# A change to a kernel

A Trainium2 kernel in raw Bass. Each change is traced through the code before it is run; then its result is given, and at the end why.

## The inputs

From the reference program:

~~~python
D_MODEL = 1024
BATCH = 1
SEQ = 256
DEPTH = 2
CHUNK = 64
N_META = 16
Q_BLOCK = 128
N_MIXERS = 2
MLA_HEADS = 16
MLA_Q_RANK = 384
MLA_KV_RANK = 256
MLA_NOPE = 64
MLA_ROPE = 32
MLA_V = 64
MLA_QK = MLA_NOPE + MLA_ROPE
ROPE_THETA = 10000.0
GLA_HEADS = 4
GLA_DK = D_MODEL // 2 // GLA_HEADS
GLA_DV = D_MODEL // GLA_HEADS
GLA_GATE_RANK = 16
GLA_TAU = 16.0
N_GROUPS = 4
EXPERTS_PER_GROUP = 8
N_EXPERTS = N_GROUPS * EXPERTS_PER_GROUP
TOP_K = 2
D_EXPERT = 256
EPS = 1e-6
N_MLA_LAYERS = (DEPTH + 1) // 2
N_GLA_LAYERS = DEPTH // 2
MLA_IN = MLA_Q_RANK + MLA_KV_RANK + MLA_ROPE
GLA_NK = GLA_HEADS * GLA_DK
GLA_NV = GLA_HEADS * GLA_DV
GLA_IN = 2 * GLA_NK + GLA_NV + GLA_GATE_RANK + GLA_NV
kernel_name = "hybrid_mla_gla_hmoe_streaming"
_drawn_inputs = setup_inputs
def setup_inputs(seed: int = 0) -> dict:
    key = jax.random.key(seed)
    ks = iter(jax.random.split(key, 40))
    f32 = jnp.float32
    def dense(shape, fan_in):
        return jax.random.normal(next(ks), shape, f32) * (fan_in ** -0.5)
    def gain(shape):
        return 1.0 + 0.01 * jax.random.normal(next(ks), shape, f32)
    def bias(shape, s):
        return s * jax.random.normal(next(ks), shape, f32)
    nm, ng = N_MLA_LAYERS, N_GLA_LAYERS
    return {
        "x": jax.random.normal(next(ks), (BATCH, SEQ, D_MODEL), f32),
        "meta_tokens": jax.random.normal(next(ks), (N_META, D_MODEL), f32),
        "norm_mix": gain((DEPTH, D_MODEL)),
        "norm_ffn": gain((DEPTH, D_MODEL)),
        "mla_w_in": dense((nm, D_MODEL, MLA_IN), D_MODEL),
        "mla_g_q": gain((nm, MLA_Q_RANK)),
        "mla_w_uq": dense((nm, MLA_Q_RANK, MLA_HEADS * MLA_QK), MLA_Q_RANK),
        "mla_g_kv": gain((nm, MLA_KV_RANK)),
        "mla_w_ukv": dense((nm, MLA_KV_RANK, MLA_HEADS * (MLA_NOPE + MLA_V)), MLA_KV_RANK),
        "mla_g_qn": gain((nm, MLA_QK)),
        "mla_g_kn": gain((nm, MLA_QK)),
        "mla_w_o": dense((nm, MLA_HEADS * MLA_V, D_MODEL), MLA_HEADS * MLA_V),
        "gla_w_in": dense((ng, D_MODEL, GLA_IN), D_MODEL),
        "gla_w_gate_up": dense((ng, GLA_GATE_RANK, GLA_NK), GLA_GATE_RANK),
        "gla_b_gate": bias((ng, GLA_NK), 0.1),
        "gla_g_out": gain((ng, GLA_DV)),
        "gla_w_o": dense((ng, GLA_NV, D_MODEL), GLA_NV),
        "moe_w_rg": dense((DEPTH, D_MODEL, N_GROUPS), D_MODEL),
        "moe_b_rg": bias((DEPTH, N_GROUPS), 0.01),
        "moe_w_re": dense((DEPTH, D_MODEL, N_EXPERTS), D_MODEL),
        "moe_b_re": bias((DEPTH, N_EXPERTS), 0.01),
        "moe_w_gate": dense((DEPTH, N_EXPERTS, D_MODEL, D_EXPERT), D_MODEL),
        "moe_w_up": dense((DEPTH, N_EXPERTS, D_MODEL, D_EXPERT), D_MODEL),
        "moe_w_down": dense((DEPTH, N_EXPERTS, D_EXPERT, D_MODEL), D_EXPERT),
    }
def setup_inputs(seed=0):
    import zlib
    import numpy as np
    out = dict(_drawn_inputs(seed))
    spreads = {}
    factors = {'mla_g_q': 5.239,
     'mla_g_kn': 3.108,
     'gla_g_out': 81.321,
     'moe_b_re': 3.875,
     'moe_b_rg': 2.756}
    for name, (base, spread) in spreads.items():
        noise = np.random.default_rng([zlib.crc32(name.encode()), seed]).standard_normal(out[name].shape)
        drawn = base * np.exp(spread * noise) if base else spread * noise
        out[name] = __import__('jax').numpy.asarray(drawn.astype(out[name].dtype))
    for name, factor in factors.items():
        out[name] = (out[name] * factor).astype(out[name].dtype)
    return out
~~~

## The kernel

This version passes the check below. Parts that the changes do not touch are left out, as marked.

~~~python
from contextlib import ExitStack
import numpy as np
import concourse.bass as bass
from concourse import mybir
F32 = mybir.dt.float32
BF16 = mybir.dt.bfloat16
I32 = mybir.dt.int32
ALU = mybir.AluOpType
ACT = mybir.ActivationFunctionType
AX = mybir.AxisListType
P = 128
D = 1024
KD = D // P
SEQ, META = 256, 16
POS = META + SEQ
CHUNK = 64
COL = [META, META + P, 0]
WID = [P, P, META]
QUAD = 32
EPS = 1e-6
HEADS, NOPE, ROPE, VD = 16, 64, 32, 64
MH = HEADS // 4
QK = NOPE + ROPE
# ... lines 24 to 27 left out
GH, GDK, GDV, GRANK, TAU = 4, 128, 256, 16, 16.0
SUB = 32
NSUB = SEQ // SUB
NG, EPG, NE, FE = 4, 8, 32, 256
SLOTS = 32
GE = 4
# ... lines 34 to 39 stand in the diff
    parts, at, w = [], {}, 0
    def put(name, a):
        nonlocal w
        full = np.zeros((P, a.shape[1]), np.float32)
        full[:a.shape[0]] = a
        parts.append(full)
        at[name] = (w, w + a.shape[1])
        w += a.shape[1]
    pr = np.arange(P)
    put("ident", np.eye(P))
    put("before", (pr[:, None] < pr[None, :]).astype(np.float32))
    put("ones", np.ones((P, POS)))
    put("slot", np.tile(np.arange(SLOTS) - OFF, (P, 1)))
    put("first", np.tile(np.arange(NE, 0, -1), (P, 1)))
    valid = np.ones((P, 3))
    valid[META:, 2] = 0
    put("valid", valid)
    col = np.arange(POS)
    put("causal", np.concatenate([(col[None, :] <= (COL[i] + pr)[:, None]) for i in (0, 1)], 1))
    half = ROPE // 2
    inv = 1.0 / (np.float32(10000.0) ** (np.arange(half, dtype=np.float32) / np.float32(half)))
    pos = np.stack([COL[0] + pr, COL[1] + pr, np.minimum(pr % QUAD, META - 1)], 1).astype(np.float32)
    ang = (pos[:, :, None] * inv.astype(np.float32)).astype(np.float32)
    cos, sin = np.cos(ang), np.sin(ang)
    put("cos", np.concatenate([cos, cos], 2).reshape(P, -1))
    put("sin", np.concatenate([sin, sin], 2).reshape(P, -1))
    cid = np.where(col < META, 0, 1 + (col - META) // CHUNK)
    rows = np.zeros((2, MASK_ROWS, POS), np.float32)
    for m in range(MASK_ROWS):
        rows[0, m] = cid == 2 * m + 1
        rows[1, m] = np.where(cid == 2 * m + 2, -BIG, 0.0)
    return np.ascontiguousarray(np.concatenate(parts, 1), dtype=np.float32), rows, at
class Links:
    def __init__(self, eng, sem):
        self.eng, self.sem, self.n = eng, sem, 0
    def __call__(self, ins):
        self.n += 1
        ins.then_inc(self.sem, 1)
        self.eng.wait_ge(self.sem, self.n)
# ... lines 79 to 81 left out
def build(nc, a, out, ctx):
    def sb(name, shape, dt=F32):
        return ctx.enter_context(nc.sbuf_tensor(name, shape, dt))
    def sem(name):
        return ctx.enter_context(nc.semaphore(name))
    _, _, at = constants()
    CW = max(e for _, e in at.values())
    cst = sb("cst", [P, CW])
    def c(name):
        return cst[:, at[name][0]:at[name][1]]
    ident, before, ones = c("ident"), c("before"), c("ones")
    h = sb("h", [P, 3, D])
    xn = sb("xn", [P, 3, KD, P])
# ... lines 95 to 101 stand in the diff
    ring, arena = mem[:, 0:3 * PART], mem[:, 3 * PART:3 * PART + ARENA]
    keep = mem[:, 3 * PART + ARENA:]
    gn = sb("gn", [P, 4, KD])
    flag = sb("flag", [1, 2], I32)
    marker = sb("marker", [1, 2])
# ... lines 107 to 122 left out
    def take(*shape, kept=False):
        n = int(np.prod(shape))
        whole, end = (keep, SHARED) if kept else (arena, ARENA)
        assert top[kept] + n <= end, (top[kept], n)
        v = whole[:, top[kept]:top[kept] + n]
        top[kept] += n
        if len(shape) == 2:
            v = v.rearrange("p (a b) -> p a b", a=shape[0])
        if len(shape) == 3:
            v = v.rearrange("p (a b c) -> p a b c", a=shape[0], b=shape[1])
        return v
    L = take(3, NG + NE, kept=True)
    E5 = take(3, NG + 1, kept=True)
    le, s1, s2, sel = (take(3, NE, kept=True) for _ in range(4))
    rm, gates = take(3, NE + GE, kept=True), take(3, NE + GE, kept=True)
    mg, m1, m2, pm, w1, w2 = (take(3, kept=True) for _ in range(6))
    g4 = take(3, NG, kept=True)
    most = take(1, kept=True)
# ... lines 141 to 149 stand in the diff
    top[0] = 0
    vt = take(3, HEADS, VD)
    qT, kT = take(HEADS, POS), take(HEADS, POS)
    zst, zrs = take(3, 2), take(3, 2)
    junk = take(QR + KVR)
    kr, krs = take(3, ROPE), take(3)
    tcq, tsq, tck, tsk = (take(3, ROPE) for _ in range(4))
    early = take(2 * QK + 7)
    gqk = early[:, 0:2 * QK].rearrange("p (m f) -> p m f", m=2)
    gcol, gc5 = early[:, 2 * QK:2 * QK + 2], early[:, 2 * QK + 2:]
    gprod = take(1)
    qst, kst, scl, krst = (take(3, HEADS) for _ in range(4))
    mx, rs, nb, ri = ([take(2), take(2)] for _ in range(4))
    mmx, mri = take(MH), take(MH)
    mp = take(MH, META)
    mpT = take(HEADS, META)
    att_top = top[0]
    cT = take(5, POS)
    rp = take(2, HEADS * ROPE)
    rpp = hflat[:, 0:4 * HEADS * ROPE].rearrange("p (i m n) -> p i m n", i=2, m=2)
    top[0] = att_top
    PR = COL[1] + POS
    prob = [take(PR), take(PR)]
    pT = [take(3 * P), take(3 * P)]
    pM = [take(SEQ), take(SEQ)]
# ... lines 175 to 185 left out
    gqT = take(GH, SEQ)
    gkT = take(GH, POS)
    ga, gb, gt = take(GH, POS), take(GH, POS), take(GH, POS)
    gv = take(3, GH * GDV)
    gr = take(2, D)
    gk = [take(GH, POS) for _ in range(3)]
    glr = take(POS)
    gos, gor = take(2, GH), take(2, GH)
    attM = take(GH, SEQ)
    gtq = gt[:, :, 0:SEQ]
    blocks = gb[:, :, META:POS].rearrange("p g (s j) -> p g s j", s=NSUB)
    ref = blocks[:, :, :, SUB // 2 - 1:SUB // 2]
    gsq = xflat[:, 2 * GH * POS:2 * GH * POS + GDV]
    att = xflat[:, 0:2 * GH * POS].rearrange("p (t g s) -> p t g s", t=2, g=GH)
    attT = [w.rearrange("p a b -> p (a b)")[:, o:o + 3 * P] for w in (ga, gt) for o in (0, 3 * P)]
    gyT = hT[:, :, META:]
    ps = ctx.enter_context(nc.psum_tensor("ps", [P, 8, 512], F32))
    names = """in_h in_c in_small in_moe in_rows w_z w_q w_kv w_mo w_gqk w_gv w_gr w_go
        act_link dve_link pool_link zeroed consts
        m_squares rstd_ok xn_act xn_dve xn_pool xn_turned hT_ok
        z_done z_rstd z_kr z_scaled c_turned cT_ok
        a_job a_act a_dve q_squared k_squared q_sums k_sums k_rstd q_ready k_ready q_roped k_roped
        mq_s mq_dif mq_exp mq_p mq_t mq_c
        s_done s_shift p_exp p_scaled p_turned pt_act pt_dve pv_done o_copied mo_done mo_add
# ... lines 210 to 216 stand in the diff
     m_squares, rstd_ok, xn_act, xn_dve, xn_pool, xn_turned, hT_ok,
     z_done, z_rstd, z_kr, z_scaled, c_turned, cT_ok,
     a_job, a_act, a_dve, q_squared, k_squared, q_sums, k_sums, k_rstd, q_ready, k_ready, q_roped, k_roped,
     mq_s, mq_dif, mq_exp, mq_p, mq_t, mq_c,
     s_done, s_shift, p_exp, p_scaled, p_turned, pt_act, pt_dve, pv_done, o_copied, mo_done, mo_add,
# ... lines 222 to 228 stand in the diff
            self.rows = sem(f"{tag}_rows")
            self.rows_in = sem(f"{tag}_rows_in")
# ... lines 231 to 236 stand in the diff
            self.hid_c = sem(f"{tag}_hid_c")
            self.ya, self.yd = sem(f"{tag}_ya"), sem(f"{tag}_yd")
            self.comb = sem(f"{tag}_comb")
            self.add = sem(f"{tag}_add")
            self.seen = sem(f"{tag}_seen")
    FAST = GroupSems("fast")
    OVER = [GroupSems(f"over{l}") for l in range(2)]
    landed = [sem(f"landed{i}") for i in range(NSLOT)]
    over_landed = [[sem(f"over{l}_landed{i}") for i in range(3)] for l in range(2)]
# ... lines 246 to 253 left out
    NT = [3, 2]
    COMB0 = [0, 2 * NT[0] * GROUPS]
    ADD0 = [0, 2 * NT[0] * GROUPS + 1]
# ... lines 257 to 259 left out
    H_DONE = [{0: (in_h, 48), 1: (in_h, 48), 2: (in_h, 48)}, {2: (mo_add, 4), 0: (mo_add, 6), 1: (mo_add, 8)},
              {0: (moe_done, 1), 1: (moe_done, 1), 2: (moe_done, 1)}, {0: (go_add, 2), 1: (go_add, 4)}]
# ... lines 262 to 266 left out
    wkv = ring[:, o_kv:o_kv + 2 * HEADS * (NOPE + VD)].rearrange("p (k n) -> p k n", k=2)
    o_cq = o_kv + 2 * HEADS * (NOPE + VD)
    cq = [ring[:, o_cq + i * 5 * P:o_cq + (i + 1) * 5 * P].rearrange("p (k q) -> p k q", k=5) for i in range(3)]
    assert o_sq + QW <= o_q and o_cq + 15 * P <= 2 * PART
# ... lines 271 to 277 stand in the diff
        before_l = sum(place(0, q) == place(l, p) for q in range(PARTS)) if l else 0
        return landed[place(l, p)], 16 * (before_l + p // NSLOT + 1)
    VO = 2 * GH * GDK
    LRO = VO + GH * GDV
# ... lines 282 to 314 left out
    def overflow(eng, l):
        eng.wait_ge(flag_ok, l + 1)
        return eng.value_load(flag[0:1, l:l + 1], min_val=0, max_val=1) != 0
    @block.sync
    def _(sp):
        sp.dma_start(h[:, 0, :], a["x"][0, 0:P, :]).then_inc(in_h, 16)
        sp.dma_start(h[:, 1, :], a["x"][0, P:SEQ, :]).then_inc(in_h, 16)
        sp.wait_ge(zeroed, 1)
        sp.dma_start(h[0:META, 2, :], a["meta_tokens"]).then_inc(in_h, 16)
        sp.dma_start(cst[:, :], a["const"]).then_inc(in_c, 16)
        sp.dma_start(gn[:, :, :], a["gains"]).then_inc(in_small, 16)
        sp.dma_start(early, a["early"]).then_inc(in_small, 16)
        sp.dma_start(wz, a["mla_w_in"][0].rearrange("(p k) n -> p k n", k=KD)).then_inc(w_z, 16)
        sp.dma_start(wq, a["mla_w_uq"][0].rearrange("(p k) n -> p k n", k=3)).then_inc(w_q, 16)
        sp.dma_start(wkv, a["mla_w_ukv"][0].rearrange("(p k) n -> p k n", k=2)).then_inc(w_kv, 16)
        for m, t in ((0, qT), (1, kT)):
            for r in range(MASK_ROWS):
                sp.dma_start(t[QK + r:QK + r + 1, :, :],
                             a["mask_rows"][m, r:r + 1].unsqueeze(1).to_broadcast([1, HEADS, POS])).then_inc(in_rows, 16)
        sp.dma_start(wmo, a["mla_o"].rearrange("p (k n) -> p k n", k=KD)).then_inc(w_mo, 16)
        sp.dma_start(late[:, :], a["late"]).then_inc(in_moe, 16)
        sp.dma_start(wgu[0:GRANK, :], a["gla_w_gate_up"][0]).then_inc(in_moe, 16)
        def load(l, g, t, slot, done):
            src = a["experts"][l, :, t]
            if isinstance(g, int):
# ... lines 340 to 346 stand in the diff
                load(l, p // 3, p % 3, place(l, p), landing(l, p)[0])
            for p in range(NSLOT, PARTS):
                sp.wait_ge(FAST.read, PARTS * l + p - NSLOT + 1)
                load(l, p // 3, p % 3, place(l, p), landing(l, p)[0])
            with sp.If(overflow(sp, l)):
                K = OVER[l]
                sp.wait_ge(FAST.read, PARTS * (l + 1))
                with sp.Fori(0, ROUNDS) as r:
                    with sp.Fori(0, GROUPS) as g:
                        for t in range(3):
# ... lines 357 to 362 stand in the diff
        for i, (slot, done) in enumerate(((0, w_gqk), (1, w_gv), (2, w_gr))):
            sp.wait_ge(FAST.read, PARTS - 3 + i)
            sp.dma_start(SLOT[slot], a["gla_parts"][i]).then_inc(done, 16)
# ... lines 366 to 375 stand in the diff
        def meta_scaled(n):
            pool.wait_ge(rstd_ok, rstd_count(n, 0))
            pool.tensor_scalar(xn[:, 2], h[:, 2, :].rearrange("p (q k) -> p k q", k=KD), rstd[:, 2:3], None,
                               ALU.mult).then_inc(xn_pool, 1)
# ... lines 380 to 391 left out
        def queries_turned(i):
            x, half = q_sb[i][:, :, NOPE:QK], ROPE // 2
# ... lines 394 to 397 left out
            pool.tensor_tensor(x[:, :, 0:half], ra[:, :, 0:half], rb_[:, :, half:], ALU.subtract)
            pool.tensor_tensor(x[:, :, half:], ra[:, :, half:], rb_[:, :, 0:half], ALU.add).then_inc(q_roped, 1)
# ... lines 400 to 417 left out
        pool.wait_ge(moe_done, 1)
# ... lines 419 to 431 left out
    def _(pe):
# ... lines 433 to 436 left out
        def turn(i, src):
            for k in range(KD):
                R = WID[i]
# ... lines 440 to 442 left out
        def mixer_out(l, w, done, ready):
            n = 2 * l + 1
            for i in range(2):
                for sem_, v in ready[i]:
                    pe.wait_ge(sem_, v)
                for b in range(2):
# ... lines 449 to 455 left out
                    mm.then_inc(done, 1)
            pe.wait_ge(hT_ok, NB[n] + NORM_TILES[n] - 1)
            pe.wait_ge(in_moe, 32)
            c0 = COL[2] if NT[l] == 3 else META
# ... lines 460 to 475 left out
        def mla():
# ... lines 477 to 492 left out
            def latents_turned(i):
                pe.wait_ge(z_scaled, i + 1)
                R = WID[i]
# ... lines 496 to 503 left out
            for j, (kind, i, n, _) in enumerate(AJOBS):
# ... lines 505 to 522 left out
                else:
# ... lines 524 to 529 left out
                    src = (q_sb if kind == "tq" else k_sb)[i]
# ... lines 531 to 555 left out
            def values(hp):
                pair = (2 * hp, 2 * hp + 1)
                pe.wait_ge(pt_dve, 2 * hp + 2)
                pe.wait_ge(pt_act, 2 * hp + 2)
                if hp >= 2:
                    pe.wait_ge(o_copied, hp - 1)
                dst = [ps[VD * m:VD * m + VD, 6 + hp % 2, :] for m in range(2)]
                for m, hd in enumerate(pair):
                    pe.matmul(dst[m][:, 0:META], vt[:, 2, hd, :], mpT[:, hd, :], start=True, stop=True)
                for m, hd in enumerate(pair):
                    pe.matmul(dst[m][:, META:POS], vt[:, 2, hd, :], pM[m], start=True, stop=False)
                for m, hd in enumerate(pair):
                    pe.matmul(dst[m][:, META:POS], vt[:, 0, hd, :], pT[m][:, 0:2 * P], start=False, stop=False)
                for m, hd in enumerate(pair):
                    mm = pe.matmul(dst[m][:, COL[1]:POS], vt[:, 1, hd, :], pT[m][:, 2 * P:3 * P], start=False, stop=True)
                mm.then_inc(pv_done, 1)
# ... lines 572 to 584 left out
            for hp in range(HEADS // 2):
                for hd in (2 * hp, 2 * hp + 1):
# ... lines 587 to 589 left out
                    if hp and hd % 2 == 0:
                        values(hp - 1)
            values(HEADS // 2 - 1)
            pe.wait_ge(w_mo, 16)
            pe.wait_ge(o_copied, HEADS // 2)
            meta_product(4, oT, range(KD), wmo, D // 4).then_inc(mo_done, 4)
            mixer_out(0, wmo, mo_done, [[], []])
        def moe(l):
            nt = NT[l]
            for m, i in enumerate(ORDER[2 * l + 1]):
# ... lines 600 to 603 left out
                mm = pe.transpose(ps[0:WID[i], 6, (NG + NE) * i:(NG + NE) * (i + 1)],
                                  lgT[0:NG + NE, COL[i]:COL[i] + WID[i]], ident[0:NG + NE, 0:NG + NE])
            mm.then_inc(lg_turned, 1)
            pe.wait_ge(sel_ok, l + 1)
            for i in range(nt):
                for j in range(i + 1):
                    mm = pe.matmul(ps[:, 7, NE * i:NE * (i + 1)], before01 if j == i else ones01, sel01[:, j, :],
                                   start=j == 0, stop=j == i)
            mm.then_inc(rank_done, 1)
            for j in range(nt):
# ... lines 614 to 671 stand in the diff
                kind, n, _, bank = JOBS[j]
                if before_me[j] is not None:
                    pe.wait_ge(*emptied[before_me[j]])
                b = ps[:, bank, :]
                if kind == "a":
                    if n == 0:
                        pe.wait_ge(*emptied[0])
                    mm = pe.matmul(b[:, 0:POS], wgu[0:GRANK, n * GDK:(n + 1) * GDK], glr[0:GRANK, :], start=True, stop=True)
                elif kind in ("lr", "q", "k"):
# ... lines 681 to 683 left out
                    c0 = META if kind == "q" else 0
                    for k in range(KD):
                        w = wlr[:, k, :] if kind == "lr" else wqk[:, k, o:o + GDK]
                        mm = pe.matmul(b[0:w.shape[1], 0:POS - c0], w, hT[:, k, c0:POS], start=k == 0, stop=k == KD - 1)
                elif kind == "v" and n == 4:
                    mm = meta_product(bank, hT, range(KD), wv, GDV)
                else:
# ... lines 691 to 694 left out
                    for k in range(KD):
                        mm = pe.matmul(b[0:WID[i], :], hT[:, k, COL[i]:COL[i] + WID[i]],
# ... lines 697 to 716 left out
            for g in range(GH):
                pe.transpose(ps[:, 2 * g, 0:P], att[:, 0, g, META:META + P], ident)
                pe.transpose(ps[:, 2 * g, P:2 * P], att[:, 1, g, META:META + P], ident)
                pe.transpose(ps[:, 2 * g, 2 * P:3 * P], att[:, 1, g, META + P:POS], ident)
# ... lines 721 to 725 left out
            for t in range(2):
                for g in range(GH):
                    dst = ps[:, 2 * t + g // 2, (g % 2) * GDV:(g % 2 + 1) * GDV]
                    cols = slice(g * GDV, (g + 1) * GDV)
                    pe.matmul(dst, attM[:, g, t * P:(t + 1) * P], gv[:, 2, cols], start=True, stop=False)
# ... lines 731 to 749 left out
    def _(act):
# ... lines 751 to 772 left out
        def mla():
# ... lines 774 to 793 left out
            def copies(i):
                H = HEADS if i < 2 else MH
                act.wait_ge(z_done, 3)
                W = 512 if i < 2 else MH * QK
                for n, j in enumerate(ajobs("q", i)):
                    act.wait_ge(a_job, j + 1)
                    act.copy(flat(q_sb[i])[:, n * W:(n + 1) * W], ps[:, abank(j), 0:W]).then_inc(a_act, 1)
# ... lines 801 to 820 left out
            def turned(i):
                for n, j in enumerate(ajobs("tq", i)):
                    act.wait_ge(a_job, j + 1)
                    src = ps[0:QK, abank(j), :].rearrange("p (h t) -> p h t", h=4)
                    if i < 2:
                        ins = act.copy(qT[0:QK, 4 * n:4 * n + 4, COL[i]:COL[i] + P], src)
                    else:
                        ins = act.copy(qT[0:QK, :, 0:META].rearrange("p (j s) t -> p s j t", j=4),
                                       src.rearrange("p s (j t) -> p s j t", j=4)[:, :, :, 0:META])
# ... lines 830 to 834 left out
            turned(0)
            scales([1, 2], [0, 1, 2])
            turned(1)
            turned(2)
            def exps(hd):
# ... lines 840 to 842 left out
                for i, o, n in ((0, 0, COL[1]), (1, COL[1], POS)):
# ... lines 844 to 847 left out
            def meta_weights(hd):
# ... lines 849 to 851 left out
                act.copy(pM[hd % 2][0:META, :], ps[0:META, 3 + 2 * (hd % 2), 0:SEQ]).then_inc(pt_act, 1)
            def heads_out(hp):
                act.wait_ge(pv_done, hp + 1)
                act.copy(oT[:, hp, :], ps[:, 6 + hp % 2, 0:POS]).then_inc(o_copied, 1)
# ... lines 856 to 868 left out
        def moe(l):
            n = 2 * l + 1
            c0 = 0 if NT[l] == 3 else META
# ... lines 872 to 875 left out
                    scaled(i)
            for m, (bank, lo, hi) in enumerate(((5, c0, COL[1]), (7, COL[1], POS))):
                act.wait_ge(lg_done, 2 * l + m + 1)
                act.copy(lgT[0:NG + NE, lo:hi], ps[0:NG + NE, bank, 0:hi - lo]).then_inc(lg_copied, 1)
# ... lines 880 to 900 stand in the diff
                act.wait_ge(g_job, j + 1)
                b = ps[:, bank, :]
                if kind == "lr":
                    ins = act.copy(glr[0:GRANK, :], b[0:GRANK, 0:POS])
                elif kind == "q":
                    ins = act.mul(gqT[:, n, :], b[:, 0:SEQ], GDK ** -0.5)
                elif kind == "k":
                    ins = act.copy(gkT[:, n, :], b[:, 0:POS])
                elif kind == "r":
                    ins = act.activation(gr[:, n // 2, (n % 2) * 512:(n % 2 + 1) * 512], b, ACT.Silu)
                elif n == 4:
                    for g in range(GH):
                        ins = act.copy(gv[0:META, 2, g * GDV:(g + 1) * GDV], b[QUAD * g:QUAD * g + META, 0:GDV])
                else:
                    i, hb = divmod(n, 2)
                    ins = act.copy(gv[0:WID[i], i, hb * 512:(hb + 1) * 512], b[0:WID[i], :])
# ... lines 917 to 938 left out
            for g in range(GH):
                act.wait_ge(g_attT, g + 1)
                act.copy(attM[0:META, g, :], ps[0:META, 2 * g + 1, 0:SEQ]).then_inc(g_aT_act, 1)
# ... lines 942 to 964 left out
    def _(dve):
        link = Links(dve, dve_link)
        TT, TS, STT = dve.tensor_tensor, dve.tensor_scalar, dve.scalar_tensor_tensor
        def gained(n, i):
            dve.wait_ge(xn_turned, NB[n] + ORDER[n].index(i) + 1)
            cols = slice(COL[i], COL[i] + WID[i])
# ... lines 971 to 978 left out
        def mixer_added(l, done, done0, added):
            n = 2 * l + 1
            for i in range(2):
                for b in range(2):
# ... lines 983 to 985 left out
                    dve.wait_ge(done, done0 + 2 * i + b + 1)
                    hh = h[:, i, b * 512:(b + 1) * 512]
                    TT(hh, hh, ps[:, 2 * i + b, :], ALU.add).then_inc(added, 1)
            gained(n, 1)
        def norm(n):
# ... lines 991 to 993 left out
            dve.tensor_reduce(ssq[:, 2:3], v, AX.X, ALU.add).then_inc(m_squares, 1)
# ... lines 995 to 1002 left out
        def mla():
# ... lines 1004 to 1012 left out
            for i in range(3):
# ... lines 1014 to 1024 left out
                R = WID[i]
                cols = slice(COL[i], COL[i] + R)
                src = [ps[:, 7, 0:3 * R], ps[:, 0, 0:2 * R]] if i == 2 else \
# ... lines 1028 to 1031 left out
            def keys_values(i):
                for n, j in enumerate(ajobs("kv", i)):
                    dve.wait_ge(a_job, j + 1)
                    src = ps[:, abank(j), :].rearrange("p (h f) -> p h f", h=4)
# ... lines 1036 to 1043 left out
            def rotary(i):
# ... lines 1045 to 1047 left out
                dve.tensor_reduce(qst[:, i, 0:Hn], sq[:, 0:Hn], AX.X, ALU.add).then_inc(q_sums, 1)
                if i == 2:
# ... lines 1050 to 1053 left out
                    TT(q_sb[i][:, :, NOPE + H:QK], ra[:, :, H:ROPE], rb_[:, :, 0:H], ALU.add).then_inc(q_ready, 1)
                dve.wait_ge(k_squared, i + 1)
                link(dve.tensor_reduce(kst[:, i, 0:Hn], sq[:, 0:Hn, 0:NOPE], AX.X, ALU.add))
                TS(kst[:, i, 0:Hn], kst[:, i, 0:Hn], krs[:, i:i + 1], None, ALU.add).then_inc(k_sums, 1)
# ... lines 1058 to 1068 left out
            for i in range(3):
# ... lines 1070 to 1072 left out
                for n, j in enumerate(ajobs("tk", i)):
                    dve.wait_ge(a_job, j + 1)
                    src = ps[0:QK, abank(j), :].rearrange("p (h t) -> p h t", h=4)
                    if i < 2:
                        dst = kT[0:QK, 4 * n:4 * n + 4, COL[i]:COL[i] + P]
                    else:
                        dst = kT[0:QK, :, 0:META].rearrange("p (j s) t -> p s j t", j=4)
                        src = src.rearrange("p s (j t) -> p s j t", j=4)[:, :, :, 0:META]
                    TS(dst, src, gprod[0:QK, 0:1], None, ALU.mult).then_inc(a_dve, 1)
# ... lines 1082 to 1128 left out
            for j in range(4):
                hh = h[0:META, 2, j * 256:(j + 1) * 256]
                TT(hh, hh, ps[QUAD * j:QUAD * j + META, 4, 0:256], ALU.add).then_inc(mo_add, 1)
            mixer_added(0, mo_done, 4, mo_add)
        def route(l):
            nt = NT[l]
            V = slice(0, nt)
            first = c("first")
            dve.wait_ge(lg_turned, l + 1)
            W = NG + NE
            src = ps[:, 6, 0:nt * W].rearrange("p (t n) -> p t n", t=nt)
            dve.wait_ge(rstd_ok, rstd_count(2 * l + 1, 1))
            for i in range(nt):
                R = slice(0, WID[i])
                ins = STT(L[R, i, :], src[R, i, :], rstd[R, i:i + 1], rb[R, l, :], ALU.mult, ALU.add)
            link(ins)
            def choose(x, best, out):
                n = x.shape[2]
                link(TT(out, x, rep(best, n), ALU.is_equal))
                link(TT(out, out, over(first[:, NE - n:], nt), ALU.mult))
# ... lines 1149 to 1152 left out
            TT(E5[:, V, 0:NG], lg, rep(mg[:, V], NG), ALU.subtract).then_inc(FAST.add, 1)
            choose(lg, mg[:, V], g4[:, V, :])
            link(TS(g4[:, V, :], g4[:, V, :], BIG, -BIG, ALU.mult, ALU.add))
            link(TT(le[:, V, :].rearrange("p t (g e) -> p t g e", g=NG), lx.rearrange("p t (g e) -> p t g e", g=NG),
                    rep3(g4[:, V, :], EPG), ALU.add))
            link(dve.tensor_reduce(m1[:, V], le[:, V, :], AX.X, ALU.max))
            choose(le[:, V, :], m1[:, V], s1[:, V, :])
            link(STT(le[:, V, :], s1[:, V, :], -3 * BIG, le[:, V, :], ALU.mult, ALU.add))
# ... lines 1161 to 1163 left out
            link(TT(sel[:, V, :], s1[:, V, :], s2[:, V, :], ALU.add))
            TT(sel01[:, V, :], sel[:, V, :], rep(c("valid")[:, V], NE), ALU.mult).then_inc(sel_ok, 1)
            dve.wait_ge(rank_done, l + 1)
            link(STT(rm[:, V, 0:NE], sel01[:, V, :], -OFF, ps[:, 7, 0:nt * NE].rearrange("p (t n) -> p t n", t=nt),
                     ALU.mult, ALU.add))
        def gate(l):
            V = slice(0, NT[l])
            dve.wait_ge(e_exp, l + 1)
            link(dve.tensor_reduce(mg[:, V], E5[:, V, 0:NG], AX.X, ALU.add))
            e2 = E5[:, V, NG:].rearrange("p t o -> p (t o)")
            link(STT(m1[:, V], e2, 1.0, mg[:, V], ALU.add, ALU.mult))
            link(dve.reciprocal(w1[:, V], m1[:, V]))
            link(TT(w2[:, V], w1[:, V], e2, ALU.mult))
            TT(s1[:, V, :], s1[:, V, :], rep(w1[:, V], NE), ALU.mult)
            link(TT(s2[:, V, :], s2[:, V, :], rep(w2[:, V], NE), ALU.mult))
            link(TT(gates[:, V, 0:NE], s1[:, V, :], s2[:, V, :], ALU.add))
        def moe(l):
            route(l)
            nt, norm_n = NT[l], 2 * l + 1
            def dispatch(K, e0, sent, between=None):
                s4, g4_ = (t[:, 0:nt, :].rearrange("p t (e s) -> p t e s", e=GE) for t in (Sg, Gg))
                slot = c("slot").unsqueeze(1).unsqueeze(1).to_broadcast([P, nt, GE, SLOTS])
                TT(s4, slot, rep3(rm[:, 0:nt, e0], SLOTS), ALU.is_equal).then_inc(K.send, 1)
                if between:
# ... lines 1188 to 1217 stand in the diff
                    opened = r * (2 * nt * GROUPS + 1) + 1
                    TS(flat(rm), flat(rm), -float(SLOTS), None, ALU.add).then_inc(K.add, 1)
                    dve.wait_ge(K.add, opened)
# ... lines 1221 to 1227 stand in the diff
            for j in mine[:4]:
                _, n, _, bank = JOBS[j]
                dve.wait_ge(g_job, j + 1)
                TS(ga[:, n, :], ps[:, bank, 0:POS], bg[:, n:n + 1], None, ALU.add).then_inc(g_dve, 1)
# ... lines 1232 to 1235 left out
            for g in range(GH):
                ins = dve.tensor_tensor_scan(gb[:, g, :], ones, ga[:, g, :], 0.0, ALU.mult, ALU.add)
# ... lines 1238 to 1245 left out
            def masked(s):
                t, j = divmod(s, NSUB // 2)
                n = META + SUB * (s + 1)
                rows = slice(32 * j, 32 * j + 32)
                dve.wait_ge(g_att, s + 1)
                TT(att[rows, t, :, 0:n], ps[rows, 0:GH, 0:n],
                   over(c("causal")[rows, t * POS:t * POS + n], GH), ALU.mult).then_inc(g_attm, 1)
# ... lines 1253 to 1284 left out
def laid_out(inputs):
    x = {n: np.asarray(v) for n, v in inputs.items()}
    def by_row(w, k):
        return w.reshape(P, k * w.shape[1])
    def by_block(w):
        return w.reshape(KD, P, w.shape[1]).transpose(1, 0, 2).reshape(P, -1)
    def pad(col):
        full = np.ones((P, 1), np.float32)
        full[:NOPE, 0] = col[:NOPE]
        return full
# ... lines 1295 to 1302 stand in the diff
                                 by_block(x["gla_w_o"][0])])
    out["mla_o"] = by_block(x["mla_w_o"][0])
    out["gains"] = np.stack([x["norm_mix"][0], x["norm_ffn"][0], x["norm_mix"][1], x["norm_ffn"][1]])\
        .reshape(4, P, KD).transpose(1, 0, 2)
    both = np.concatenate([x["mla_g_qn"][0], x["mla_g_kn"][0]])
    out["early"] = np.concatenate([np.tile(both, (P, 1)), pad(x["mla_g_qn"][0]), pad(x["mla_g_kn"][0]),
                                   by_row(x["mla_g_q"][0][:, None], 3), by_row(x["mla_g_kv"][0][:, None], 2)], 1)
    router = np.concatenate([x["moe_w_rg"], x["moe_w_re"]], 2).reshape(2, P, -1)
    bias = np.concatenate([x["moe_b_rg"], x["moe_b_re"]], 1).reshape(1, -1)
    out["late"] = np.concatenate([router[0], router[1], np.tile(bias, (P, 1)), by_row(w[:, ro - GRANK:ro], KD),
                                  x["gla_b_gate"][0].reshape(GH, P).T, x["gla_g_out"][0].reshape(GDV // P, P).T], 1)
    return {n: np.ascontiguousarray(v, dtype=np.float32) for n, v in out.items()}
def kernel(**inputs):
# ... lines 1316 to 1319 left out
    arrays = {n: np.ascontiguousarray(inputs[n]) for n in NAMES}
# ... lines 1321 to 1323 left out
    out = nc.dram_tensor("out_0", (1, SEQ, D), F32, kind="ExternalOutput").ap()
# ... lines 1325 to 1327 left out
~~~

## The check

Each version is built for the chip and then run in the instruction-level simulator with its race detector on. The run must end, and the outputs must be finite and agree with the reference within bounds. A version can fail by a data race, a semaphore race, a deadlock, NaN or inf, wrong values, a read of memory that it has not written, or a refusal by the build. The simulator fills memory that was never written with NaN and refuses most reads of bytes that still belong to an earlier tile.

## Change 1, to the kernel above

~~~diff
--- before.py
+++ after.py
@@ -34,6 +34,7 @@
 GROUPS = NE // GE
 OFF = 1000.0
 COMBINE = [0, 1, 7, 3, 4, 2]
+PIPED = [1, 7, 3, 4, 0, 2]
 ROUNDS = -(-POS // SLOTS) - 1
 LATE = 2 * (KD + 1) * (NG + NE) + KD * GRANK + GH + GDV // P
 def constants():
@@ -95,7 +96,7 @@
     hT = sb("hT", [P, KD, POS])
     PART = 8192
     NSLOT = 5
-    ARENA = 2 * PART + 1808
+    ARENA = 2 * PART + 1824
     SHARED = 1026
     mem = sb("mem", [P, 3 * PART + ARENA + SHARED])
     SLOT = [mem[:, i * PART:(i + 1) * PART] for i in range(NSLOT)]
@@ -141,9 +142,9 @@
     lgT = take(POS, kept=True)
     top[0] = 2 * PART
     Sg, Gg = take(3, GE * SLOTS), take(3, GE * SLOTS)
-    ex = take(FE)
     hid, hidT = take(2, P), take(2, P)
-    GT = take(POS)
+    GT = [take(POS), take(POS)]
+    hid_q = hid.rearrange("p k q -> p q k")
     hflat = hT[:, :, :].rearrange("p k n -> p (k n)")
     xe = hflat[:, 0:KD * P].rearrange("p (k q) -> p k q", k=KD)
     ysb = hflat[:, KD * P:KD * P + D]
@@ -210,7 +211,7 @@
         g_job g_act g_dve g_abs g_log gq_dif gq_exp gq_ok gk_dif gk_exp gk_ok g_att g_attm
         g_attT g_aT_act g_aT_dve g_o g_orstd g_y g_yT g_yT_act g_yT_dve go_done go_add
         lg_done lg_copied lg_turned e_dif e_exp sel_ok rank_done count_done
-        flag_ok moe_done stored"""
+        flag_ok moe_done stored half_landed"""
     S = {n: sem(n) for n in names.split()}
     (in_h, in_c, in_small, in_moe, in_rows, w_z, w_q, w_kv, w_mo, w_gqk, w_gv, w_gr, w_go,
      act_link, dve_link, pool_link, zeroed, consts,
@@ -222,7 +223,7 @@
      g_job, g_act, g_dve, g_abs, g_log, gq_dif, gq_exp, gq_ok, gk_dif, gk_exp, gk_ok, g_att, g_attm,
      g_attT, g_aT_act, g_aT_dve, g_o, g_orstd, g_y, g_yT, g_yT_act, g_yT_dve, go_done, go_add,
      lg_done, lg_copied, lg_turned, e_dif, e_exp, sel_ok, rank_done, count_done,
-     flag_ok, moe_done, stored) = S.values()
+     flag_ok, moe_done, stored, half_landed) = S.values()
     class GroupSems:
         def __init__(self, tag):
             self.send = sem(f"{tag}_send")
@@ -231,6 +232,7 @@
             self.turn = sem(f"{tag}_turn")
             self.turned = sem(f"{tag}_turned")
             self.read = sem(f"{tag}_read")
+            self.half = sem(f"{tag}_half")
             self.silu = sem(f"{tag}_silu")
             self.hid = sem(f"{tag}_hid")
             self.hid_t = sem(f"{tag}_hid_t")
@@ -271,7 +273,9 @@
     wmo, wqk, wv, wrr, wgo = (SLOT[i].rearrange("p (k n) -> p k n", k=KD) for i in (2, 0, 1, 2, 0))
     HK = KD // 2
     WSLOT = [r.rearrange("p (e n) -> p e n", e=GE) for r in SLOT]
+    DSLOT = [r.rearrange("p (b e k n) -> p b e k n", b=2, e=GE, k=2) for r in SLOT]
     PARTS = 3 * GROUPS
+    HALF = PART // 2
     def place(l, p):
         return (p + l) % NSLOT
     def landing(l, p):
@@ -340,7 +344,11 @@
                 src = src[g]
             else:
                 src = src[bass.ds(g, 1)].rearrange("g p n -> (g p) n")
-            sp.dma_start(SLOT[slot], src).then_inc(done, 16)
+            if isinstance(g, int) and 3 * g + t == PARTS - 1:
+                sp.dma_start(SLOT[slot][:, 0:HALF], src[:, 0:HALF]).then_inc(half_landed, 16)
+                sp.dma_start(SLOT[slot][:, HALF:], src[:, HALF:]).then_inc(done, 16)
+            else:
+                sp.dma_start(SLOT[slot], src).then_inc(done, 16)
         def experts(l, first):
             for p, wait in first:
                 sp.wait_ge(*wait)
@@ -357,6 +365,7 @@
                             load(l, g, t, t, over_landed[l][t])
                         sp.wait_ge(K.read, 3 * GROUPS * r + 3 * g + 3)
                         sp.sem_inc(K.seen, 1)
+                sp.wait_ge(moe_done, l + 1)
         sp.wait_ge(k_sums, 3)
         turned = (a_job, len(AJOBS))
         experts(0, [(0, turned), (1, turned), (3, (o_copied, HEADS // 2)), (4, (o_copied, HEADS // 2)), (2, (mo_done, 8))])
@@ -366,10 +375,12 @@
         sp.wait_ge(g_job, K_END)
         sp.dma_start(SLOT[0], a["gla_parts"][3]).then_inc(w_go, 16)
         experts(1, [(0, (g_job, V_END)), (1, (g_job, R_END)), (2, (g_yT, 2)), (3, (g_yT, 2)), (4, (go_done, 4))])
-        for i in range(2):
-            sp.wait_ge(moe_done, 2)
-            sp.dma_start(out[0, i * P:(i + 1) * P, :], h[:, i, :]).then_inc(stored, 16)
-        sp.wait_ge(stored, 32)
+        for b in range(2):
+            for i in range(2):
+                cols = slice(b * 512, (b + 1) * 512)
+                sp.wait_ge(FAST.add, ADD0[1] + 1 + 2 * NT[1] * (GROUPS - 1) + NT[1] * b + i + 1)
+                sp.dma_start(out[0, i * P:(i + 1) * P, cols], h[:, i, cols]).then_inc(stored, 16)
+        sp.wait_ge(stored, 64)
     @block.gpsimd
     def _(pool):
         link = Links(pool, pool_link)
@@ -614,58 +625,101 @@
                 mm = pe.matmul(ps[:, 5, 0:NE], ones01, sel01[:, j, :], start=j == 0, stop=j == nt - 1)
             mm.then_inc(count_done, 1)
             pe.wait_ge(*xn_ready(2 * l + 1, 1))
-            def group(K, n, sent, added, w, here):
-                pe.wait_ge(K.send, 2 * sent + (-1))
-                pe.wait_ge(K.add, added)
+            def gather(K, n):
                 for k in range(KD):
                     for i in range(nt):
                         mm = pe.matmul(ps[:, k // 4, (k % 4) * P:(k % 4 + 1) * P], xn[:, i, k, :], Sg[:, i, :],
                                        start=i == 0, stop=i == nt - 1)
                     if k % 4 == 3:
                         mm.then_inc(K.rows, 1)
-                pe.wait_ge(K.send, 2 * sent)
+            def gates_turned(K):
                 for i in range(nt):
                     R = WID[i]
                     mm = pe.transpose(ps[:, 4, COL[i]:COL[i] + R], Gg[0:R, i, :], ident[0:R, 0:R])
                 mm.then_inc(K.turn, 1)
-                for m in range(2):
-                    pe.wait_ge(*here[m])
-                    for k in range(KD):
-                        if not m and k % HK == 0:
-                            pe.wait_ge(K.rows_in, 2 * n + (k // HK + 1))
-                        for j in range(GE):
-                            mm = pe.matmul(ps[32 * j:32 * j + 32, 2, m * FE:(m + 1) * FE],
-                                           xe[:, k, 32 * j:32 * j + 32], w[m][:, j, k * FE:(k + 1) * FE],
-                                           start=k == 0 and m == 0, stop=k == KD - 1, skip_group_check=True)
-                    mm.then_inc(K.read, 1)
+            def expand(K, n, m, w):
+                for k in range(KD):
+                    if not m and k % HK == 0:
+                        pe.wait_ge(K.rows_in, 2 * n + (k // HK + 1))
+                    for j in range(GE):
+                        mm = pe.matmul(ps[32 * j:32 * j + 32, 2, m * FE:(m + 1) * FE],
+                                       xe[:, k, 32 * j:32 * j + 32], w[:, j, k * FE:(k + 1) * FE],
+                                       start=k == 0 and m == 0, stop=k == KD - 1, skip_group_check=True)
+                mm.then_inc(K.read, 1)
+            def hidden_turned(K, n):
                 pe.wait_ge(K.hid, n + 1)
                 for k in range(2):
                     mm = pe.transpose(ps[:, 3, k * P:(k + 1) * P], hid[:, k, :], ident)
                 mm.then_inc(K.hid_t, 1)
+            def contract(K, b, w):
+                for k in range(2):
+                    for j in range(GE):
+                        mm = pe.matmul(ps[32 * j:32 * j + 32, 5 + b, :], hidT[:, k, 32 * j:32 * j + 32],
+                                       w[:, b, j, k, :], start=k == 0, stop=k == 1)
+                mm.then_inc(K.half if b == 0 else K.read, 1)
+            def combine(K, n, b, banks, back):
+                pe.wait_ge(K.turned, n + 1)
+                pe.wait_ge(K.ya if b == 0 else K.yd, n + 1)
+                for i in range(nt):
+                    pe.matmul(ps[0:WID[i], banks[nt * b + i], :], back[:, COL[i]:COL[i] + WID[i]],
+                              ysb[:, b * 512:(b + 1) * 512], start=True, stop=True).then_inc(K.comb, 1)
+            def spilled(K, n, sent, added):
+                pe.wait_ge(K.send, 2 * sent + (-1))
+                pe.wait_ge(K.add, added)
+                gather(K, n)
+                pe.wait_ge(K.send, 2 * sent)
+                gates_turned(K)
+                for m in range(2):
+                    pe.wait_ge(over_landed[l][m], 16 * n + 16)
+                    expand(K, n, m, WSLOT[m])
+                hidden_turned(K, n)
                 pe.wait_ge(K.hid_c, n + 1)
-                pe.wait_ge(*here[2])
-                for k in range(2):
-                    for b in range(2):
-                        for j in range(GE):
-                            mm = pe.matmul(ps[32 * j:32 * j + 32, 5 + b, :], hidT[:, k, 32 * j:32 * j + 32],
-                                           w[2][:, j, k * D + b * 512:k * D + (b + 1) * 512], start=k == 0, stop=k == 1)
-                mm.then_inc(K.read, 1)
-                pe.wait_ge(K.turned, n + 1)
-                pe.wait_ge(K.ya, n + 1)
-                pe.wait_ge(K.yd, n + 1)
-                for i in range(nt):
-                    for b in range(2):
-                        pe.matmul(ps[0:WID[i], COMBINE[2 * i + b], :], GT[:, COL[i]:COL[i] + WID[i]],
-                                  ysb[:, b * 512:(b + 1) * 512], start=True, stop=True).then_inc(K.comb, 1)
+                pe.wait_ge(over_landed[l][2], 16 * n + 16)
+                for b in range(2):
+                    contract(K, b, DSLOT[2])
+                for b in range(2):
+                    combine(K, n, b, COMBINE, GT[0])
+            def part(p):
+                pe.wait_ge(*landing(l, p))
+                return (DSLOT if p % 3 == 2 else WSLOT)[place(l, p)]
+            n0 = GROUPS * l
+            pe.wait_ge(FAST.add, ADD0[l] + 1)
+            pe.wait_ge(FAST.send, 2 * n0 + 1)
+            gather(FAST, n0)
+            pe.wait_ge(FAST.send, 2 * n0 + 2)
+            gates_turned(FAST)
+            expand(FAST, n0, 0, part(0))
+            expand(FAST, n0, 1, part(1))
             for g in range(GROUPS):
-                group(FAST, g + GROUPS * l, g + (GROUPS + 1) * l + 1, 2 * nt * g + ADD0[l] + 1,
-                      [WSLOT[place(l, 3 * g + t)] for t in range(3)], [landing(l, 3 * g + t) for t in range(3)])
+                n, last = n0 + g, g == GROUPS - 1
+                pe.wait_ge(FAST.add, ADD0[l] + 1 + 2 * nt * g)
+                if not last:
+                    pe.wait_ge(FAST.send, 2 * n + 3)
+                    gather(FAST, n + 1)
+                hidden_turned(FAST, n)
+                if not last:
+                    pe.wait_ge(FAST.send, 2 * n + 4)
+                    gates_turned(FAST)
+                pe.wait_ge(FAST.hid_c, n + 1)
+                if last:
+                    pe.wait_ge(half_landed, 16 * (l + 1))
+                    contract(FAST, 0, DSLOT[place(l, PARTS - 1)])
+                    combine(FAST, n, 0, PIPED, GT[g % 2])
+                    contract(FAST, 1, part(PARTS - 1))
+                    combine(FAST, n, 1, PIPED, GT[g % 2])
+                else:
+                    w = part(3 * g + 2)
+                    contract(FAST, 0, w)
+                    contract(FAST, 1, w)
+                    expand(FAST, n + 1, 0, part(3 * g + 3))
+                    combine(FAST, n, 0, PIPED, GT[g % 2])
+                    combine(FAST, n, 1, PIPED, GT[g % 2])
+                    expand(FAST, n + 1, 1, part(3 * g + 4))
             with pe.If(overflow(pe, l)):
                 with pe.Fori(0, ROUNDS) as r:
                     with pe.Fori(0, GROUPS) as g:
                         n = r * GROUPS + g
-                        group(OVER[l], n, n + r + 1, 2 * nt * n + r + 1, WSLOT,
-                              [(over_landed[l][t], 16 * n + 16) for t in range(3)])
+                        spilled(OVER[l], n, n + r + 1, 2 * nt * n + r + 1)
         def gla():
             pe.wait_ge(hT_ok, NB[3])
             def job(j):
@@ -880,21 +934,36 @@
             scaled(1)
             act.wait_ge(e_dif, l + 1)
             act.activation(E5[:, 0:NT[l], :], E5[:, 0:NT[l], :], ACT.Exp).then_inc(e_exp, 1)
-            def group(K, n):
+            def gates_copied(K, n, back):
                 act.wait_ge(K.turn, n + 1)
-                act.copy(GT[:, c0:POS], ps[:, 4, c0:POS]).then_inc(K.turned, 1)
+                act.copy(back[:, c0:POS], ps[:, 4, c0:POS]).then_inc(K.turned, 1)
+            def gated(K, n):
                 act.wait_ge(K.read, 3 * n + 2)
-                act.activation(ex, ps[:, 2, 0:FE], ACT.Silu).then_inc(K.silu, 1)
+                act.activation(hid_q, ps[:, 2, 0:FE].rearrange("p (q k) -> p q k", k=2), ACT.Silu).then_inc(K.silu, 1)
+            def hidden_copied(K, n):
                 act.wait_ge(K.hid_t, n + 1)
                 act.copy(flat(hidT), ps[:, 3, 0:2 * P]).then_inc(K.hid_c, 1)
-                act.wait_ge(K.read, 3 * n + 3)
+            def half_out(K, n):
+                act.wait_ge(K.half, n + 1)
                 act.copy(ysb[:, 0:512], ps[:, 5, :]).then_inc(K.ya, 1)
-            with act.Fori(0, GROUPS) as g:
-                group(FAST, g + GROUPS * l)
+            n0 = GROUPS * l
+            gates_copied(FAST, n0, GT[0])
+            for g in range(GROUPS):
+                gated(FAST, n0 + g)
+                hidden_copied(FAST, n0 + g)
+                if g < GROUPS - 1:
+                    if g:
+                        act.wait_ge(FAST.comb, COMB0[l] + 2 * NT[l] * g)
+                    gates_copied(FAST, n0 + g + 1, GT[(g + 1) % 2])
+                half_out(FAST, n0 + g)
             with act.If(overflow(act, l)):
                 with act.Fori(0, ROUNDS) as r:
                     with act.Fori(0, GROUPS) as g:
-                        group(OVER[l], r * GROUPS + g)
+                        n = r * GROUPS + g
+                        gates_copied(OVER[l], n, GT[0])
+                        gated(OVER[l], n)
+                        hidden_copied(OVER[l], n)
+                        half_out(OVER[l], n)
         def gla():
             def evac(j):
                 kind, n, _, bank = JOBS[j]
@@ -1188,30 +1257,43 @@
                     between()
                 dve.wait_ge(K.send, 2 * sent + (-1))
                 TT(g4_, s4, rep3(gates[:, 0:nt, e0], SLOTS), ALU.mult).then_inc(K.send, 1)
-            def group(K, n, g, sent, combined):
+            def rows_kept(K, n):
                 for b in range(2):
                     dve.wait_ge(K.rows, 2 * n + (b + 1))
                     TT(xe[:, 4 * b:4 * b + 4, :], ps[:, b, :].rearrange("p (k q) -> p k q", k=4),
                        rep(gn[:, norm_n, 4 * b:4 * b + 4], P), ALU.mult).then_inc(K.rows_in, 1)
-                dve.wait_ge(K.turn, n + 1)
-                dispatch(K, bass.ds(GE * g + GE, GE), sent)
+            def hidden(K, n):
                 dve.wait_ge(K.silu, n + 1)
-                TT(hid.rearrange("p k q -> p q k"), ex.rearrange("p (q k) -> p q k", k=2),
-                   ps[:, 2, FE:2 * FE].rearrange("p (q k) -> p q k", k=2), ALU.mult).then_inc(K.hid, 1)
+                TT(hid_q, hid_q, ps[:, 2, FE:2 * FE].rearrange("p (q k) -> p q k", k=2), ALU.mult).then_inc(K.hid, 1)
+            def half_out(K, n):
                 dve.wait_ge(K.read, 3 * n + 3)
                 dve.tensor_copy(ysb[:, 512:], ps[:, 6, :]).then_inc(K.yd, 1)
+            def added(K, combined, banks, b):
                 for i in range(nt):
-                    for b in range(2):
-                        dve.wait_ge(K.comb, combined + (2 * i + b + 1))
-                        hh = h[0:WID[i], i, b * 512:(b + 1) * 512]
-                        TT(hh, hh, ps[0:WID[i], COMBINE[2 * i + b], :], ALU.add).then_inc(K.add, 1)
-            K = FAST
-            dispatch(K, slice(0, GE), (GROUPS + 1) * l + 1, lambda: gate(l))
+                    dve.wait_ge(K.comb, combined + (nt * b + i + 1))
+                    hh = h[0:WID[i], i, b * 512:(b + 1) * 512]
+                    TT(hh, hh, ps[0:WID[i], banks[nt * b + i], :], ALU.add).then_inc(K.add, 1)
+            n0 = GROUPS * l
+            dispatch(FAST, slice(0, GE), n0 + 1, lambda: gate(l))
             dve.wait_ge(count_done, l + 1)
             link(dve.tensor_reduce(most[0:1], ps[0:1, 5, 0:NE], AX.X, ALU.max))
             TS(flag[0:1, l:l + 1], most[0:1], float(SLOTS), None, ALU.is_gt).then_inc(flag_ok, 1)
-            with dve.Fori(0, GROUPS) as g:
-                group(K, g + GROUPS * l, g, g + ((GROUPS + 1) * l + 2), g * (2 * nt) + COMB0[l])
+            rows_kept(FAST, n0)
+            dve.wait_ge(FAST.turn, n0 + 1)
+            dispatch(FAST, slice(GE, 2 * GE), n0 + 2)
+            for g in range(GROUPS):
+                hidden(FAST, n0 + g)
+                if g < GROUPS - 1:
+                    rows_kept(FAST, n0 + g + 1)
+                if g == GROUPS - 1:
+                    added(FAST, COMB0[l] + 2 * nt * g, PIPED, 0)
+                half_out(FAST, n0 + g)
+                if g < GROUPS - 2:
+                    dve.wait_ge(FAST.turn, n0 + g + 2)
+                    dispatch(FAST, slice(GE * (g + 2), GE * (g + 3)), n0 + g + 3)
+                if g < GROUPS - 1:
+                    added(FAST, COMB0[l] + 2 * nt * g, PIPED, 0)
+                added(FAST, COMB0[l] + 2 * nt * g, PIPED, 1)
             with dve.If(overflow(dve, l)):
                 K = OVER[l]
                 with dve.Fori(0, ROUNDS) as r:
@@ -1221,7 +1303,13 @@
                     dispatch(K, slice(0, GE), r * (GROUPS + 1) + 1)
                     with dve.Fori(0, GROUPS) as g:
                         n = r * GROUPS + g
-                        group(K, n, g, n + r + 2, n * (2 * nt))
+                        rows_kept(K, n)
+                        dve.wait_ge(K.turn, n + 1)
+                        dispatch(K, bass.ds(GE * g + GE, GE), n + r + 2)
+                        hidden(K, n)
+                        half_out(K, n)
+                        for b in range(2):
+                            added(K, n * (2 * nt), COMBINE, b)
             dve.memset(marker[0:1, l:l + 1], 0.0).then_inc(moe_done, 1)
         def gla():
             mine = [j for j in range(len(JOBS)) if JOBS[j][2] == "dve"]
@@ -1295,8 +1383,11 @@
     def parts(w, k):
         w = w.reshape(2, GROUPS, GE, P, k * w.shape[3])
         return w.transpose(0, 1, 3, 2, 4).reshape(2, GROUPS, P, -1)
+    def halves(w):
+        w = w.reshape(2, GROUPS, GE, P, 2, 2, D // 2).transpose(0, 1, 3, 5, 2, 4, 6)
+        return w.reshape(2, GROUPS, P, -1)
     out = {}
-    out["experts"] = np.stack([parts(x["moe_w_gate"], KD), parts(x["moe_w_up"], KD), parts(x["moe_w_down"], 2)], 2)
+    out["experts"] = np.stack([parts(x["moe_w_gate"], KD), parts(x["moe_w_up"], KD), halves(x["moe_w_down"])], 2)
     w = x["gla_w_in"][0]
     vo, ro = 2 * GH * GDK, 2 * GH * GDK + GH * GDV + GRANK
     out["gla_parts"] = np.stack([by_row(w[:, 0:vo], KD), by_row(w[:, vo:ro - GRANK], KD), by_row(w[:, ro:], KD),
~~~

### Trace

1. Hunks, in order.
- `PIPED = [1, 7, 3, 4, 0, 2]` is a second list of PSUM banks. `ARENA` grows by 16 words.
- `ex` goes, `GT` becomes two tiles, and `hid_q` is a view of `hid`.
- New semaphores are `half_landed` and a `half` in each `GroupSems`. `DSLOT` and `HALF` are added.
- SP splits the load of the last part, adds a wait on `moe_done`, and stores the output in four pieces.
- PE's `group` becomes `gather`, `gates_turned`, `expand`, `hidden_turned`, `contract` and `combine`, pipelined over an unrolled loop.
- ACT and DVE are unrolled to match, with Silu written to `hid_q` and the multiply done in place.
- `halves` changes the host layout of the down weights.

2. Space. The arena after `2 * PART` holds Sg and Gg (2·384 = 768), hid and hidT (512), and GT (2·272 = 544). The sum is 1824, exactly the new `ARENA`. The growth is 64 bytes per partition.

3. Layout. `halves` reshapes to (l, g, e, p, k, b, n) and transposes by (0,1,3,5,2,4,6) to (l, g, p, b, e, k, n). `DSLOT` reads "(b e k n)". These agree, and `w[:, b, j, k, :]` is a [128, 512] operand. The first half of the slot is b = 0, which is what `half_landed` covers.

4. Does the dispatch chain count correctly? In layer 0, n0 = 0. `dispatch(..., n0 + 1)` raises send to 1 and 2, and PE waits for 1 and 2. The second dispatch, sent = 2, raises it to 3 and 4; at g = 0 PE waits `2 * n + 3` = 3 and 4. Inside the loop g = 0 to 5 dispatches groups 2 to 7, eight in all. In layer 1, n0 = 8 and the first wait is 17, after 16 increments. The overwrite of Sg and Gg follows `dve.wait_ge(FAST.turn, n0 + g + 2)`, which follows the gather on PE. The counts hold.

5. Can the engines block each other? At g = 0 PE gathers group 1, which needs send 3, already given. DVE then does hidden(0), which needs Silu after read = 2, given by the two expands before the loop. PE's hidden_turned(0) needs hid = 1. ACT copies hidT, then the gates of group 1, then waits for `K.half`. PE contracts, raising half to 1 and read to 3. DVE has already done `rows_kept(1)`, so expand(1, 0) finds rows_in = 4. For g = 7, PE does contract 0, combine 0, contract 1, combine 1; DVE does added 0, half_out, added 1, in the same order. No cycle appears.

6. Banks of the pipeline for a non-last group. `gather` writes 0 and 1, `hidden_turned` 3, `gates_turned` 4, `contract` 5 and 6, and `expand` 2. `combine` writes `banks[nt * b + i]`. With nt = 2: b = 0 uses 1, 7 and b = 1 uses 3, 4. With nt = 3 (layer 0, `NT = [3, 2]`): b = 0 uses 1, 7, 3 and b = 1 uses 4, 0, 2.

7. Bank 4 holds the gates of group n+1 when combine(n, 1) writes it; is ACT's copy done? `combine` waits only for turned n+1, not n+2. ACT, however, performs `gates_copied(FAST, n0 + g + 1, ...)` before `half_out`, whose `K.ya` PE awaits in combine(n, 0). The Trainium skill's PSUM page calls ScalarE a strict FIFO, and the waited increment fires on a later ACT instruction. This closes. Banks 0 and 1 are released by the `rows_in` waits in expand(n+1, 0), and bank 3 by `hid_c`.

8. Bank 2 in layer 0. PE's order at g = 0 is:
`expand(FAST, n + 1, 0, part(3 * g + 3))`
`combine(FAST, n, 0, ...)`
`combine(FAST, n, 1, ...)`
`expand(FAST, n + 1, 1, part(3 * g + 4))`
The first expand leaves group 1's gate product in bank 2, columns 0:256, on all 128 partitions. Who reads it before the next write? `gated(FAST, 1)` waits for read 3·1 + 2 = 5. Read is 3 after contract(0), 4 after expand(1, 0) and 5 only after expand(1, 1). So the gate product must survive both combines.

9. Does it? combine(0, 1) at i = 2 takes `PIPED[3 + 2]` = 2 and `WID[2]` = 16, so it writes `ps[0:16, 2, 0:512]` with `start=True`. That replaces the gate product of slots 0 to 15 of expert j = 0 of group 1 with a piece of group 0's meta output. It also sets written-bits in quadrant 0 for all 512 columns. Then expand(1, 1) writes columns 256:512 with start false (`start=k == 0 and m == 0`), so partitions 0 to 15 accumulate the up product onto the combine's data. Both halves of `hid` for those slots are then wrong, on any schedule.

10. Is expand(1, 1) at least ordered after DVE's read of the meta piece? DVE reads `ps[0:WID[i], banks[nt * b + i], :]`, that is `ps[0:16, 2, :]`, in `added(FAST, ..., PIPED, 1)`, after its comb count. PE's expand(1, 1) has only `part(3 * g + 4)` in front, a weight landing; the `rows_in` wait applies only for `not m`. The wait on `FAST.add` comes at the head of g = 1, after expand(1, 1) is issued. So the PE write to `ps[0:32, 2, 256:512]` and the DVE read of `ps[0:16, 2, 0:512]` share bytes with nothing between them. The skill's PSUM page says a TensorE write and a VectorE read of one bank and quadrant must be semaphore-guarded. PE issues expand(1, 1) right behind the last combine matmul, while DVE still has two or more adds ahead of this one, so the overlap is real.

11. The same read meets another partner. After read = 5 ACT's `gated(FAST, 1)` reads bank 2, columns 0:256, partitions 0:128, while DVE may still be reading it for the meta add. ACT's earlier waits do not cover that add. This repeats for g = 0 to 6 of layer 0. In layer 1, bank 2 is never used by a combine.

12. Remaining places. The GT halves: `gates_copied` into `GT[(g + 1) % 2]` waits for comb 2·NT·g, so the combines of group g-1 have read that tile. ysb: half n+2 follows combine(n, 0) on PE. For the stores, `FAST.add` thresholds for layer 1 are 49 + 1 + 28 + 2b + i + 1, matching the order b then i. Overflow additions to `h` are ordered by SP's conditional `sp.wait_ge(moe_done, l + 1)`, which covers them.

13. Weighing. Two consequences come from `PIPED[5]` = 2 in layer 0's first trip: an unordered PE write against DVE's read, which the race detector should meet during the run, and wrong expert activations, which would appear only in the final comparison. Both hold regardless of data. The race is met first, so a data race on PSUM bank 2 is forecast, with wrong values as the alternative.

Verdict before the run: it fails with a data race (chance of passing: 4 in 100).

### Result

The version failed with a data race.

~~~text
PsumBankConflict: PSUM bank conflict (core 0): DVE READ(ps) and the earlier PE WRITE(ps) both use PSUM bank 2, partitions 0-31, and nothing orders them: the earlier instruction is PE instruction #716 and engine DVE is only synchronized with PE instructions through #699.
Prior Instruction I-1258 :  PE Matmult out=[dt.float32@ps_set+1280:[[4096, 32], [1, 256]]] in=[dt.float32@mem_set+33792:[[43810, 128], [1, 256]], dt.float32@hT_set+512:[[2176, 128], [1, 32]]] start_tensor_calc=False stop_tensor_calc=False tile_size=(128, 32) tile_position=(0, 0) 
Current Instruction I-4932 : DVE TensorTensor wait:S[fast_comb]>=6 out=[dt.float32@h_set+2560:[[3072, 16], [1, 512]]] in=[dt.float32@h_set+2560:[[3072, 16], [1, 512]], dt.float32@ps_set+1024:[[4096, 16], [1, 512]]] op=AluOpType.add  update:S[fast_add]++1
~~~

## Trying a fix

Steps 8 to 10 found this. Prior instruction #716 writes `ps_set+1280`, bank 2 from column 256: `expand(FAST, 1, 1)`, `j` 0, `k` 4. DVE's read at `ps_set+1024`, behind `fast_comb>=6`, is group 0's meta add through `PIPED[5]` = 2. That bank must be one `expand` does not hold.

~~~diff
--- before.py
+++ after.py
@@ -35,5 +35,5 @@
 OFF = 1000.0
 COMBINE = [0, 1, 7, 3, 4, 2]
-PIPED = [1, 7, 3, 4, 0, 2]
+PIPED = [1, 7, 3, 4, 0, 6]
 ROUNDS = -(-POS // SLOTS) - 1
 LATE = 2 * (KD + 1) * (NG + NE) + KD * GRANK + GH + GDV // P
~~~

`combine(n, 1)` waits for `K.yd`, so DVE has copied bank 6 before the meta piece enters it. The next `contract` into bank 6 follows the next group's `FAST.add` wait, which counts that add. Bank 2 then carries only the two products, which also cures the wrong values of step 9. No count or space total moves. The remaining risk is a later fault that this early stop hid, in the overflow path, the split load or the stores. Chance of passing: 88 in 100.

The patched version passed the check.

The run confirms that moving `PIPED[5]` to 6 lets both layers finish with values in bounds; it was not run on a chip. The patch cures the fault: the meta product gets another bank, no wait is added, and no overlap is given up. One forecast clause is too wide: "Bank 2 then carries only the two products" is true of the fast groups, while `COMBINE` still ends in 2 for `spilled`. There `pe.wait_ge(K.add, added)` guards it, so nothing else needs mending.

## Why change 1 failed

The deciding rule is on the Trainium skill's PSUM page: accesses by two engines to one bank and quadrant need a semaphore between them. A weight landing orders PE behind a DMA, not behind DVE's add.

The original kernel also ended `COMBINE` in 2, but `pe.wait_ge(K.add, added)` headed each group, before its expands.

A run on a chip would also go wrong: the page lists such pairs, when they meet in time, as collisions, and the combine also overwrites gate products that Silu has not read.

The trace in hindsight. Step 10 decided it, with the bank list of step 6: it named the exact write and read that the message reports.

Recounted: the arena sum 1824, read value 5 before Silu, send 17 in layer 1, and the store base 49 + 1 + 28 all stand.

The lost gate product of steps 8 and 9 and the ACT read of step 11 were not reported, since the check stopped first; the combine's write over the gate product had by then been issued, as the reported PE write follows it in PE order. The patched version has neither, as no fast combine uses bank 2 there. Its pass also supports, in the simulator, the closures of steps 4, 5, 7 and 12, except that nothing printed shows whether the run took the overflow path of step 12.

To carry over. When a loop is pipelined so that the next group's matmuls surround this group's combine, list for every combine bank its last reader and next writer at each tile count (here the fault shows only at nt = 3), and find the wait that replaced the one at the old group's head.
